# A change to a kernel

A Trainium2 kernel in Tile for eight cores. Each change is traced through the code before it is run; then its result is given, and at the end why.

## The inputs

From the reference program:

~~~python
D_MODEL = 1024
BATCH = 1
SEQ = 1024
DEPTH = 4
N_MIXERS = 3
BLOCK_Q = 128
EPS = 1e-6
GLA_HEADS = 4
GLA_KEY_DIM = D_MODEL // 2
GLA_VAL_DIM = D_MODEL
GLA_DK = GLA_KEY_DIM // GLA_HEADS
GLA_DV = GLA_VAL_DIM // GLA_HEADS
GLA_GATE_RANK = 16
GLA_GATE_NORMALIZER = 16.0
GLA_CHUNK = 64
GLA_IN = 2 * GLA_KEY_DIM + 2 * GLA_VAL_DIM + GLA_GATE_RANK
MLA_HEADS = 16
MLA_Q_RANK = 256
MLA_KV_RANK = 128
MLA_NOPE = 128
MLA_ROPE = 64
MLA_V = 128
MLA_WIDTH = MLA_HEADS * MLA_V
MLA_IN = MLA_Q_RANK + MLA_KV_RANK + MLA_ROPE + MLA_WIDTH
ROPE_THETA = 10000.0
SB_HEADS = 16
SB_HEAD_DIM = 64
SB_WIDTH = SB_HEADS * SB_HEAD_DIM
SB_IN = 4 * SB_WIDTH
N_GLA_LAYERS = (DEPTH + 2) // 3
N_MLA_LAYERS = (DEPTH + 1) // 3
N_SB_LAYERS = DEPTH // 3
kernel_name = "interleaved_gla_mla_stickbreaking_trunk"
_drawn_inputs = setup_float32
def setup_float32(seed: int = 0) -> dict:
    key = jax.random.key(0)
    ks = jax.random.split(key, 20)
    def w(k, shape, fan_in):
        return jax.random.normal(k, shape, jnp.float32) * (fan_in ** -0.5)
    def gain(k, shape):
        return 1.0 + 0.01 * jax.random.normal(k, shape, jnp.float32)
    nA, nB, nC = N_GLA_LAYERS, N_MLA_LAYERS, N_SB_LAYERS
    return {
        "x": jax.random.normal(ks[0], (BATCH, SEQ, D_MODEL), jnp.float32),
        "norm_g": gain(ks[1], (DEPTH, D_MODEL)),
        "final_g": gain(ks[2], (D_MODEL,)),
        "gla_w_in": w(ks[3], (nA, D_MODEL, GLA_IN), D_MODEL),
        "gla_w_gate2": w(ks[4], (nA, GLA_GATE_RANK, GLA_KEY_DIM), GLA_GATE_RANK),
        "gla_b_gate": 0.1 * jax.random.normal(ks[5], (nA, GLA_KEY_DIM), jnp.float32),
        "gla_norm_g": gain(ks[6], (nA, GLA_DV)),
        "gla_w_out": w(ks[7], (nA, GLA_VAL_DIM, D_MODEL), GLA_VAL_DIM),
        "mla_w_in": w(ks[8], (nB, D_MODEL, MLA_IN), D_MODEL),
        "mla_q_norm_g": gain(ks[9], (nB, MLA_Q_RANK)),
        "mla_kv_norm_g": gain(ks[10], (nB, MLA_KV_RANK)),
        "mla_w_uq": w(ks[11], (nB, MLA_Q_RANK, MLA_HEADS * (MLA_NOPE + MLA_ROPE)), MLA_Q_RANK),
        "mla_w_ukv": w(ks[12], (nB, MLA_KV_RANK, MLA_HEADS * (MLA_NOPE + MLA_V)), MLA_KV_RANK),
        "mla_w_out": w(ks[13], (nB, MLA_WIDTH, D_MODEL), MLA_WIDTH),
        "sb_w_in": w(ks[14], (nC, D_MODEL, SB_IN), D_MODEL),
        "sb_w_out": w(ks[15], (nC, SB_WIDTH, D_MODEL), SB_WIDTH),
    }
def setup_float32(seed=0):
    import zlib
    import numpy as np
    out = dict(_drawn_inputs(seed))
    spreads = {}
    factors = {'norm_g': 2.99,
     'final_g': 5.568,
     'gla_norm_g': 6.571,
     'mla_q_norm_g': 8.0,
     'mla_kv_norm_g': 8.0}
    for name, (base, spread) in spreads.items():
        noise = np.random.default_rng([zlib.crc32(name.encode()), seed]).standard_normal(out[name].shape)
        drawn = base * np.exp(spread * noise) if base else spread * noise
        out[name] = __import__('jax').numpy.asarray(drawn.astype(out[name].dtype))
    for name, factor in factors.items():
        out[name] = (out[name] * factor).astype(out[name].dtype)
    return out
def setup_inputs():
    return {k: jnp.asarray(v).astype(jnp.bfloat16) for k, v in setup_float32(0).items()}
~~~

## The kernel

This version passes the check below.

~~~python
import contextlib
import numpy as np
import ml_dtypes
import concourse.bass as bass
from concourse import mybir
DT = mybir.dt.bfloat16
H = mybir.dt.float16
F32 = mybir.dt.float32
AF = mybir.ActivationFunctionType
ALU = mybir.AluOpType
AX = mybir.AxisListType
G8 = [list(range(8))]
MESH = ("core_a", "core_b", "hbm")
EPS = 1e-6
NEG = -1e30
def input_shard_spec():
    return {
        "x": (None, MESH, None),
        "mla_w_uq": (None, None, MESH),
        "mla_w_ukv": (None, None, MESH),
    }
def _bf(a):
    return np.ascontiguousarray(a).astype(ml_dtypes.bfloat16)
def _consts():
    i = np.arange(128)
    s, t = i[:, None], i[None, :]
    ident = np.eye(128)
    mid = np.where(t < 64, 31, 95)
    m1 = -((s <= t).astype(np.float64) - (s <= mid)) / 16.0
    sv = i[:, None]
    m2 = -np.concatenate(
        [sv <= 31, sv <= 95, sv > 31, sv > 95, (sv > 31) & (sv <= 63), (sv > 63) & (sv <= 95), sv >= 0, sv < 0], axis=1
    ).astype(np.float64) / 16.0
    cm = (s <= t).astype(np.float64)
    mla_neg = np.where(t > s, NEG, 0.0)
    sb_neg = np.where(t <= s, NEG, 0.0)
    ntri = np.where(s >= t, -1.0, 0.0)
    nones = -np.ones((128, 128))
    mend = -(s > t).astype(np.float64) / 16.0
    packed = np.concatenate([ident, 0.5 * ident, m1, cm, mla_neg, sb_neg, ntri, nones, mend, m2], axis=1)
    pos = np.arange(1024, dtype=np.float64)
    inv = 10000.0 ** (-np.arange(0, 64, 2, dtype=np.float64) / 64)
    ang = pos[:, None] * inv[None, :]
    c, sn = np.cos(ang), np.sin(ang)
    c64 = np.concatenate([c, c], axis=1)
    s64 = np.concatenate([-sn, sn], axis=1)
    tab_tok = np.concatenate([c64, s64], axis=1)
    tab_t = 192.0 ** -0.5 * np.concatenate([np.tile(c64.T, (2, 1)), np.tile(s64.T, (2, 1))], axis=1)
    id16 = np.concatenate([ident, 0.5 * ident, 512.0 * ident, 8.0 * ident], axis=1)
    return _bf(packed), tab_tok.astype(np.float16), tab_t.astype(np.float16), id16.astype(np.float16)
class K:
    pass
def kernel(tc, ins, outs):
    nc = tc.nc
    with (
        tc.sbuf_pool(name="wts", bufs=1) as wp,
        tc.sbuf_pool(name="act", bufs=1) as ap,
        tc.sbuf_pool(name="work", bufs=2) as kp,
    ):
        ET = mybir.EngineType
        with tc.manual_schedule(engines={ET.PE, ET.Activation, ET.DVE, ET.Pool}):
            _build(tc, nc, ins, outs[0], wp, ap, kp)
def _build(tc, nc, ins, out, wp, ap, kp):
    packed, tab_tok, tab_t, id16 = _consts()
    d_id16 = nc.inline_tensor(id16, name="c_id16")
    d_pack = nc.inline_tensor(packed, name="c_pack")
    d_tok = nc.inline_tensor(tab_tok, name="c_tok")
    d_tabt = nc.inline_tensor(tab_t, name="c_tabt")
    pid = nc.sync.partition_id()
    cur = K()
    @contextlib.contextmanager
    def banks(n1, n2, ns=0):
        with tc.psum_pool(name="ps", bufs=1, reuse_waits="tile") as pp:
            cur.pp, cur.n1, cur.n2, cur.ns = pp, n1, n2, ns
            yield
    def b1(shape, dt=F32):
        return cur.pp.tile(shape, dt, name="b1", tag="b1", bufs=cur.n1)
    def bs(shape, dt=F32):
        return cur.pp.tile(shape, dt, name="bs", tag="bs", bufs=cur.ns)
    def b2(shape, dt=F32):
        return cur.pp.tile(shape, dt, name="b2", tag="b2", bufs=cur.n2)
    x = ap.tile([128, 1024], F32, name="x")
    dummy = ap.tile([128, 1], F32, name="dummy")
    dumo = ap.tile([128, 1], F32, name="dumo")
    nc.vector.memset(dummy[:], 0.0)
    def preload(func):
        nc.scalar.activation(dumo[:], dummy[:], func)
    preload(AF.Softplus)
    xb = kp.tile([128, 1024], DT, name="xb", tag="h", bufs=1)
    nc.sync.dma_start(out=xb[:], in_=ins["x"][0])
    cst = wp.tile([128, 1160], DT, name="cst")
    cst16 = wp.tile([128, 512], H, name="cst16")
    ident, _, m1, cm, mla_neg, sb_neg, ntri, nones, mend = (cst[:, 128 * i:128 * i + 128] for i in range(9))
    m2 = cst[:, 1152:1160]
    ident16, hident, xident, oident = (cst16[:, 128 * i:128 * i + 128] for i in range(4))
    inflight = []
    cfg = K()
    cfg.depth = 4
    def wload(out, in_):
        i = nc.sync.dma_start(out=out, in_=in_)
        if len(inflight) >= cfg.depth:
            tc.add_manual_dep(i.ins, inflight[-cfg.depth].ins.name,
                              mybir.DependencyInfo(mybir.DependencyClass.Sync, mybir.DependencyReason.DATA),
                              reason="bounded loads in flight")
        inflight.append(i)
        return i
    def bcast_row(src, n, name):
        t = wp.tile([128, n], DT, name=name)
        nc.sync.dma_start(out=t[:], in_=src.to_broadcast([128, n]))
        return t
    gB = [None] * 5
    def load_gain(i):
        src = ins["norm_g"][i:i + 1, :] if i < 4 else ins["final_g"][:].unsqueeze(0)
        t = wp.tile([128, 1024], DT, name="gain", tag="gain", bufs=2)
        (nc.sync.dma_start if i == 0 else wload)(out=t[:], in_=src.to_broadcast([128, 1024]))
        gB[i] = t
    def s2(i, shape, dt=DT):
        return kp.tile(shape, dt, name=f"s2_{i}", tag=f"s2_{i}", bufs=1)
    load_gain(0)
    nc.sync.dma_start(out=cst16[:], in_=d_id16[:, :])
    def load_gla(j, w):
        win = ins["gla_w_in"][j].rearrange("(k p) n -> p k n", p=128)
        w.a = wp.tile([128, 8, 16], DT, name="gla_a", tag="gla_a")
        small = nc.sync
        small.dma_start(out=w.a[:], in_=win[:, :, 3072:3088])
        w.g2 = wp.tile([17, 512], DT, name="gla_g2", tag="gla_g2")
        small.dma_start(out=w.g2[0:16], in_=ins["gla_w_gate2"][j])
        small.dma_start(out=w.g2[16:17], in_=ins["gla_b_gate"][j:j + 1, :])
        w.gn = wp.tile([128, 256], DT, name="gla_gn", tag="gla_gn")
        w.part = [None] * 4
        for i, lo, n in ((1, 512, 512), (2, 1024, 1024), (0, 0, 512), (3, 2048, 1024)):
            t = wp.tile([128, 8, n], DT, name=f"gla_w{i}", tag=f"gla_w{i}")
            st = 1024 // n
            for k in range(0, 8, st):
                wload(out=t[:, k:k + st], in_=win[:, k:k + st, lo:lo + n])
            w.part[i] = t
            if i == 1 and j == 0 or i == 3 and j == 1:
                if j == 0:
                    wload(out=cst[:], in_=d_pack[:, :])
                nc.sync.dma_start(out=w.gn[:], in_=ins["gla_norm_g"][j:j + 1, :].to_broadcast([128, 256]))
    def load_gla_out(w, j, tag_out):
        w.out = wp.tile([128, 8, 1024], DT, name="gla_out", tag=tag_out)
        wo = ins["gla_w_out"][j].rearrange("(k p) n -> p k n", p=128)
        for k in range(8):
            wload(out=w.out[:, k], in_=wo[:, k])
    def load_mla():
        w = K()
        win = ins["mla_w_in"][0].rearrange("(k p) n -> p k n", p=128)
        w.lat = wp.tile([128, 8, 512], DT, name="mla_lat", tag="mla_lat")
        for k in range(0, 8, 2):
            wload(out=w.lat[:, k:k + 2, 0:448], in_=win[:, k:k + 2, 0:448])
        w.uq = wp.tile([128, 2, 384], DT, name="mla_uq")
        wload(out=w.uq[:], in_=ins["mla_w_uq"][0].rearrange("(k p) n -> p k n", p=128))
        w.ukv = wp.tile([128, 512], DT, name="mla_ukv")
        nc.sync.dma_start(out=w.ukv[:], in_=ins["mla_w_ukv"][0])
        w.gq = bcast_row(ins["mla_q_norm_g"][0:1, :], 256, "gq")
        w.gkv = bcast_row(ins["mla_kv_norm_g"][0:1, :], 128, "gkv")
        w.tok = wp.tile([128, 128], H, name="tabtok")
        nc.sync.dma_start(out=w.tok[:], in_=d_tok[bass.ds(pid * 128, 128), :])
        w.tab = wp.tile([128, 2048], H, name="tabt")
        wload(out=w.tab[:], in_=d_tabt[:, :])
        w.g = []
        for i in range(2):
            t = wp.tile([128, 8, 1024], DT, name=f"mla_g{i}", tag=f"slotC{i}")
            for c in range(0, 1024, 512):
                for k in range(0, 8, 2):
                    wload(out=t[:, k:k + 2, c:c + 512],
                          in_=win[:, k:k + 2, 448 + 1024 * i + c:960 + 1024 * i + c])
            w.g.append(t)
        w.out = []
        wo = ins["mla_w_out"][0].rearrange("(k p) n -> p k n", p=128)
        for i in range(8):
            t = wp.tile([128, 2, 1024], DT, name=f"mla_out{i}", tag=f"slotD{i}")
            for k in range(2):
                wload(out=t[:, k], in_=wo[:, 2 * i + k])
            w.out.append(t)
        return w
    def mla_swaps(w):
        nc.gpsimd.tensor_copy(w.lat[:, :, 448:480], w.lat[:, :, 416:448])
        nc.gpsimd.tensor_copy(w.lat[:, :, 480:512], w.lat[:, :, 384:416])
        w.qr = wp.tile([128, 2, 128], DT, name="mla_qr")
        w.qs = wp.tile([128, 2, 128], DT, name="mla_qs")
        for h in range(2):
            o = 192 * h + 128
            nc.gpsimd.tensor_copy(w.qr[:, :, 64 * h:64 * h + 64], w.uq[:, :, o:o + 64])
            nc.gpsimd.tensor_copy(w.qs[:, :, 64 * h:64 * h + 32], w.uq[:, :, o + 32:o + 64])
            nc.gpsimd.tensor_copy(w.qs[:, :, 64 * h + 32:64 * h + 64], w.uq[:, :, o:o + 32])
    sbw = ins["sb_w_in"][0].rearrange("(k p) n -> p k n", p=128)
    def load_sb_qkv(w):
        def cols(dst, lo, n):
            st = 1024 // n
            for k in range(0, 8, st):
                wload(out=dst[:, k:k + st], in_=sbw[:, k:k + st, lo:lo + n])
        w.k = wp.tile([128, 8, 1024], DT, name="sb_k", tag="gla_w2")
        cols(w.k, 1024, 1024)
        w.q = wp.tile([128, 8, 1024], DT, name="sb_q", tag="gla_w3")
        cols(w.q, 0, 1024)
        w.v = []
        for i in range(2):
            w.v.append(wp.tile([128, 8, 512], DT, name=f"sb_v{i}", tag=f"gla_w{i}"))
            cols(w.v[i], 2048 + 512 * i, 512)
    def load_sb_g(w):
        w.g = wp.tile([128, 8, 1024], DT, name="sb_g", tag="slotC0")
        for k in range(8):
            wload(out=w.g[:, k], in_=sbw[:, k, 3072:4096])
    def load_sb_out(w):
        w.out = wp.tile([128, 8, 1024], DT, name="sb_out", tag="slotB")
        wo = ins["sb_w_out"][0].rearrange("(k p) n -> p k n", p=128)
        for k in range(8):
            wload(out=w.out[:, k], in_=wo[:, k])
    wg0 = K()
    load_gla(0, wg0)
    load_gla_out(wg0, 0, "slotB")
    cfg.depth = 3
    load_gain(1)
    wm = load_mla()
    ws = K()
    nhalf = ap.tile([128, 4], F32, name="nhalf")
    nc.vector.memset(nhalf[:], -0.5)
    SPL = [(0, 512), (512, 256), (768, 256)]
    def rstd_of(ssq, n, width):
        ms = kp.tile([128, n], F32, name="ms", tag="ms", bufs=4)
        nc.vector.tensor_scalar(ms[:], ssq, 1.0 / width, EPS, op0=ALU.mult, op1=ALU.add)
        r = kp.tile([128, n], F32, name="rstd", tag="rstd", bufs=4)
        nc.gpsimd.tensor_tensor(out=r[:], in0=ms[:], in1=nhalf[:, 0:n], op=ALU.pow)
        return r
    class Norm:
        def __init__(self, gb):
            self.gb = gb
            self.ssq = kp.tile([128, 3], F32, name="ssq", tag="ssq")
            self.xg = kp.tile([128, 1024], H, name="xg", tag="xg", bufs=1)
            self.junk = kp.tile([128, 512], DT, name="junk", tag="junk", bufs=1)
            self.part = kp.tile([128, 1], F32, name="part", tag="part")
        def piece(self, i, add):
            o, n = SPL[i]
            sl = slice(o, o + n)
            if add is not None:
                nc.vector.tensor_tensor(out=x[:, sl], in0=x[:, sl], in1=add, op=ALU.add)
                src = x[:, sl]
            else:
                src = xb[:, sl]
            nc.scalar.activation(self.junk[:, 0:n], src, AF.Square, accum_out=self.ssq[:, i:i + 1])
            if i == 2:
                nc.vector.scalar_tensor_tensor(out=self.part[:], in0=self.ssq[:, 0:1], scalar=1024.0 * EPS,
                                               in1=self.ssq[:, 1:2], op0=ALU.add, op1=ALU.add)
            nc.vector.scalar_tensor_tensor(out=self.xg[:, sl], in0=src, scalar=0.0625, in1=self.gb[:, sl],
                                           op0=ALU.mult, op1=ALU.mult)
        def rstd(self):
            ms = kp.tile([128, 1], F32, name="ms", tag="ms", bufs=4)
            nc.vector.tensor_tensor(out=ms[:], in0=self.ssq[:, 2:3], in1=self.part[:], op=ALU.add)
            r = kp.tile([128, 1], F32, name="rstd", tag="rstd", bufs=4)
            nc.gpsimd.tensor_tensor(out=r[:], in0=ms[:], in1=nhalf[:, 0:1], op=ALU.pow)
            return r
        def hT(self):
            r = self.rstd()
            dg = kp.tile([128, 128], H, name="ndg", tag="dg", bufs=4)
            nc.vector.tensor_scalar(dg[:], xident, r[:], None, op0=ALU.mult)
            hT = kp.tile([128, 8, 128], H, name="hT", tag="hT")
            for c in range(0, 8, 4):
                pt = b1([128, 4, 128])
                for i in range(4):
                    nc.tensor.matmul(pt[:, i], self.xg[:, 128 * (c + i):128 * (c + i) + 128], dg[:],
                                     start=True, stop=True)
                if c == 0:
                    nc.vector.tensor_copy(hT[:, c:c + 4], pt[:])
                else:
                    nc.scalar.copy(hT[:, c:c + 4], pt[:])
            return hT
    def transpose_to(dst, src, n):
        for c in range(0, n, 4):
            m = min(4, n - c)
            pt = b1([128, m, 128], H)
            for i in range(m):
                nc.tensor.transpose(pt[:, i], src[:, 128 * (c + i):128 * (c + i) + 128], ident16)
            if c % 8 == 0:
                nc.vector.tensor_copy(dst[:, c:c + m], pt[:])
            else:
                nc.scalar.copy(dst[:, c:c + m], pt[:])
    def out_proj(lhs, w, groups, gb):
        po = [b1([128, 512]) for _ in range(3)]
        last = groups[-1][-1]
        first = groups[0][0]
        nm = Norm(gb)
        for ks in groups:
            for i, (o, n) in enumerate(SPL):
                for k in ks:
                    nc.tensor.matmul(po[i][:, 0:n], lhs(k), w(k)[:, o:o + n], start=k == first, stop=k == last)
        for i, (o, n) in enumerate(SPL):
            nm.piece(i, po[i][:, 0:n])
        return nm
    def gla(nm, w, gb, hook=None):
        alT = kp.tile([17, 128], H, name="alT", tag="alT", bufs=1)
        at = s2(14, [128, 4, 128], H)
        snd2 = s2(8, [128, 8, 128], H)
        nc.gpsimd.memset(alT[:], 1.0)
        nc.gpsimd.memset(at[64:128, :, 0:64], 0.0)
        nc.gpsimd.memset(snd2[:, 0], 0.0)
        hT = nm.hT()
        pa = b1([16, 128])
        for k in range(8):
            nc.tensor.matmul(pa[:], w.a[:, k], hT[:, k], start=k == 0, stop=k == 7)
        nc.vector.tensor_copy(alT[0:16], pa[:])
        pk = b1([128, 512])
        for k in range(2):
            nc.tensor.matmul(pk[:], hT[:, k], w.part[1][:, k], start=k == 0, stop=False)
        pz = b1([128, 512])
        nc.tensor.matmul(pz[:], alT[:], w.g2[:], start=True, stop=True)
        sp = s2(10, [128, 512], H)
        nc.scalar.activation(sp[:], pz[:], AF.Softplus, scale=-1.0)
        for k in range(2, 8):
            nc.tensor.matmul(pk[:], hT[:, k], w.part[1][:, k], start=False, stop=k == 7)
        pv = [b1([128, 512]) for _ in range(2)]
        v = s2(3, [128, 1024], H)
        def vproj(c):
            for k in range(8):
                nc.tensor.matmul(pv[c][:], hT[:, k], w.part[2][:, k, 512 * c:512 * c + 512],
                                 start=k == 0, stop=k == 7)
            nc.scalar.copy(v[:, 512 * c:512 * c + 512], pv[c][:])
        pd = b1([128, 512])
        for k in range(4):
            nc.tensor.matmul(pv[0][:], hT[:, k], w.part[2][:, k, 0:512], start=k == 0, stop=False)
        nc.tensor.matmul(pd[:], mend, sp[:], start=True, stop=True)
        paux = b1([128, 4, 8])
        for h in range(4):
            nc.tensor.matmul(paux[:, h], sp[:, 128 * h:128 * h + 128], m2, start=True, stop=True)
        for k in range(4, 8):
            nc.tensor.matmul(pv[0][:], hT[:, k], w.part[2][:, k, 0:512], start=False, stop=k == 7)
        ed = s2(1, [128, 512], F32)
        nc.scalar.activation(ed[:], pd[:], AF.Exp)
        eaux = kp.tile([128, 4, 8], F32, name="eaux", tag="eaux", bufs=1)
        nc.scalar.activation(eaux[:], paux[:], AF.Exp)
        kdec = s2(11, [128, 512], H)
        nc.vector.tensor_tensor(out=kdec[:], in0=pk[:], in1=ed[:], op=ALU.mult)
        nc.scalar.copy(v[:, 0:512], pv[0][:])
        snd = s2(6, [128, 8, 65], F32)
        rcv = s2(7, [128, 8, 65], F32)
        sndb, rcvb = snd.bitcast(H), rcv.bitcast(H)
        nc.vector.tensor_copy(
            snd[:, :, 64:65].rearrange("p (h e) o -> p h e o", e=2),
            eaux[:, :, 6:7].unsqueeze(2).to_broadcast([128, 4, 2, 1]))
        vproj(1)
        pkv = [b1([128, 2, 256]) for _ in range(2)]
        for h in range(4):
            nc.tensor.matmul(pkv[h // 2][:, h % 2], kdec[:, 128 * h:128 * h + 128], v[:, 256 * h:256 * h + 256],
                             start=True, stop=True)
        nc.vector.tensor_copy(sndb[:, 0:4, 0:128], pkv[0][:].rearrange("p h (e c) -> p (h e) c", e=2))
        nc.scalar.copy(sndb[:, 4:8, 0:128], pkv[1][:].rearrange("p h (e c) -> p (h e) c", e=2))
        with tc.collective(replica_groups=G8, shared_outs=[rcv[:]], sems=1) as cc:
            n = cc.remote_dma_broadcast_einops(rcv[:], snd[:], remote_sem=cc.sems[0], rearrange="R p S c -> S p R c")
            cc.wait_inc(cc.sems[0], n, acquire=[rcv[:]])
        pc = b1([128, 4, 128])
        for h in range(4):
            nc.tensor.matmul(pc[:, h], sp[:, 128 * h:128 * h + 128], m1, start=True, stop=True)
        cq = s2(0, [128, 4, 128], F32)
        nc.vector.tensor_scalar(cq[:], pc[:], 42.0, -42.0, op0=ALU.min, op1=ALU.max)
        em = s2(1, [128, 4, 128], F32)
        ep = s2(2, [128, 4, 128], F32)
        nc.scalar.activation(em[:], cq[:], AF.Exp, scale=-1.0)
        nc.scalar.activation(ep[:], cq[:], AF.Exp)
        pkT, pqT = b1([128, 4, 128]), b1([128, 4, 128])
        for i, p in ((1, pkT), (0, pqT)):
            for h in range(4):
                for k in range(8):
                    nc.tensor.matmul(p[:, h], w.part[i][:, k, 128 * h:128 * h + 128], hT[:, k],
                                     start=k == 0, stop=k == 7)
        kf = s2(16, [128, 4, 128], F32)
        nc.vector.tensor_tensor(out=kf[:], in0=pkT[:], in1=em[:], op=ALU.mult)
        khi = s2(0, [128, 2, 4, 128])
        klo = s2(17, [128, 2, 4, 128])
        nc.scalar.copy(khi[:, 0], kf[:])
        nc.gpsimd.tensor_tensor(out=klo[:, 0], in0=kf[:], in1=khi[:, 0], op=ALU.subtract)
        kx = s2(12, [128, 2, 4, 64], H)
        nc.vector.tensor_tensor(out=kx[:, 0], in0=kf[:, :, 0:64],
                                in1=eaux[:, :, 4:5].to_broadcast([128, 4, 64]), op=ALU.mult)
        sin = s2(9, [128, 8, 128], H)
        nc.vector.tensor_copy(snd2[:, 1], rcvb[:, 0, 0:128])
        for r in range(2, 8):
            for e in range(2):
                sl = slice(64 * e, 64 * e + 64)
                nc.vector.scalar_tensor_tensor(out=snd2[:, r, sl], in0=snd2[:, r - 1, sl],
                                               scalar=rcv[:, r - 1, 64:65], in1=rcvb[:, r - 1, sl],
                                               op0=ALU.mult, op1=ALU.add)
        with tc.collective(replica_groups=G8, shared_outs=[sin[:]], sems=1) as cc:
            n = cc.remote_dma_broadcast_einops(sin[:], snd2[:], remote_sem=cc.sems[0], rearrange="R p S c -> S p R c")
            cc.wait_inc(cc.sems[0], n, acquire=[sin[:]])
        qf = s2(1, [128, 4, 128], F32)
        nc.vector.scalar_tensor_tensor(out=qf[:], in0=pqT[:], scalar=128.0 ** -0.5, in1=ep[:],
                                       op0=ALU.mult, op1=ALU.mult)
        nc.scalar.copy(khi[:, 1], qf[:])
        nc.vector.tensor_tensor(out=klo[:, 1], in0=qf[:], in1=khi[:, 1], op=ALU.subtract)
        nc.gpsimd.tensor_tensor(out=kx[:, 1], in0=qf[:, :, 64:128],
                                in1=eaux[:, :, 5:6].to_broadcast([128, 4, 64]), op=ALU.mult)
        qt = s2(15, [128, 4, 128], H)
        nc.gpsimd.tensor_tensor(out=qt[:].rearrange("p h (e t) -> p h e t", e=2),
                                in0=qf[:].rearrange("p h (e t) -> p h e t", e=2),
                                in1=eaux[:, :, 0:2].unsqueeze(3).to_broadcast([128, 4, 2, 64]), op=ALU.mult)
        sgT = s2(4, [128, 8, 128], H)
        def gate(c):
            pg = b1([128, 4, 128])
            for i in range(4):
                m = c + i
                for k in range(8):
                    nc.tensor.matmul(pg[:, i], w.part[3][:, k, 128 * m:128 * m + 128], hT[:, k],
                                     start=k == 0, stop=k == 7)
            th = s2(5, [128, 4, 128], H) if c == 0 else s2(11, [128, 4, 128], H)
            nc.scalar.activation(th[:], pg[:], AF.Tanh, scale=0.5)
            return th, pg
        def gate_end(c, tp):
            nc.vector.scalar_tensor_tensor(out=sgT[:, c:c + 4], in0=tp[0][:], scalar=1.0, in1=tp[1][:],
                                           op0=ALU.add, op1=ALU.mult)
        g0 = gate(0)
        pat = b1([128, 4, 128])
        for h in range(4):
            for e in range(2):
                sl = slice(64 * e, 64 * e + 64)
                trip = [(khi, khi), (klo, khi), (khi, klo)]
                for i, (ka, qa) in enumerate(trip):
                    nc.tensor.matmul(pat[sl, h, sl], ka[:, 0, h, sl], qa[:, 1, h, sl], start=i == 0, stop=i == 2)
        for h in range(4):
            nc.tensor.matmul(pat[0:64, h, 64:128], kx[:, 0, h], kx[:, 1, h], start=True, stop=True)
        nc.scalar.copy(at[0:64, :, 64:128], pat[0:64, :, 64:128])
        for e in range(2):
            sl = slice(64 * e, 64 * e + 64)
            nc.vector.tensor_tensor(out=at[sl, :, sl], in0=pat[sl, :, sl],
                                    in1=cm[sl, sl].unsqueeze(1).to_broadcast([64, 4, 64]), op=ALU.mult)
        po = [b1([128, 2, 256]) for _ in range(2)]
        for h in range(4):
            p = po[h // 2][:, h % 2]
            nc.tensor.matmul(p, at[:, h], v[:, 256 * h:256 * h + 256], start=True, stop=False)
            nc.tensor.matmul(p, qt[:, h], sin[:, 2 * h:2 * h + 2].rearrange("p a b -> p (a b)"),
                             start=False, stop=True)
        gssq = kp.tile([128, 4], F32, name="gssq", tag="gssq")
        junk = kp.tile([128, 256], DT, name="gjunk", tag="gjunk", bufs=1)
        og = s2(2, [128, 1024], H)
        ogT = kp.tile([128, 8, 128], H, name="ogT", tag="hT")
        rs = []
        gate_end(0, g0)
        for b in range(2):
            for h in (2 * b, 2 * b + 1):
                nc.scalar.activation(junk[:], po[b][:, h % 2], AF.Square, accum_out=gssq[:, h:h + 1])
            nc.vector.scalar_tensor_tensor(out=og[:, 512 * b:512 * b + 512].rearrange("p (a c) -> p a c", a=2),
                                           in0=po[b][:], scalar=0.0625,
                                           in1=w.gn[:].unsqueeze(1).to_broadcast([128, 2, 256]),
                                           op0=ALU.mult, op1=ALU.mult)
            rs.append(rstd_of(gssq[:, 2 * b:2 * b + 2], 2, 256.0))
        dgs = []
        for h in range(4):
            dg = kp.tile([128, 128], H, name="odg", tag="dg", bufs=4)
            nc.vector.tensor_scalar(dg[:], oident, rs[h // 2][:, h % 2:h % 2 + 1], None, op0=ALU.mult)
            dgs.append(dg)
        g4 = gate(4)
        if hook:
            hook()
        pts = [b1([128, 4, 128]) for _ in range(2)]
        for k in range(8):
            nc.tensor.matmul(pts[k // 4][:, k % 4], og[:, 128 * k:128 * k + 128], dgs[k // 2][:], start=True, stop=True)
        for b in range(2):
            if b == 1:
                gate_end(4, g4)
            nc.vector.tensor_tensor(out=ogT[:, 4 * b:4 * b + 4], in0=pts[b][:], in1=sgT[:, 4 * b:4 * b + 4], op=ALU.mult)
        return out_proj(lambda k: ogT[:, k], lambda k: w.out[:, k], [list(range(8))], gb)
    def gate_T(hT, wgt, c, dst):
        pg = b1([128, 4, 128])
        for i in range(4):
            for k in range(8):
                nc.tensor.matmul(pg[:, i], wgt[:, k, 128 * (c + i):128 * (c + i) + 128], hT[:, k],
                                 start=k == 0, stop=k == 7)
        th = s2(11 + (c // 4) % 2, [128, 4, 128], H)
        nc.scalar.activation(th[:], pg[:], AF.Tanh, scale=0.5)
        def end():
            nc.vector.scalar_tensor_tensor(out=dst, in0=th[:], scalar=1.0, in1=pg[:], op0=ALU.add, op1=ALU.mult)
        return end
    def mla(nm, w):
        hT = nm.hT()
        latT = wp.tile([128, 4, 8, 128], H, name="latT", tag="slotB")
        lat = kp.tile([128, 512], H, name="lat", tag="s2_7", bufs=1)
        lsnd = kp.tile([128, 4, 128], H, name="lsnd", tag="s2_8", bufs=1)
        plA, plB = b1([128, 256]), b1([128, 256])
        for p, o in ((plA, 256), (plB, 0)):
            for k in range(8):
                nc.tensor.matmul(p[:], hT[:, k], w.lat[:, k, o:o + 256], start=k == 0, stop=k == 7)
        junk = kp.tile([128, 256], DT, name="gjunk", tag="gjunk", bufs=1)
        t1 = kp.tile([128, 64], F32, name="t1", tag="t1", bufs=1)
        t2 = kp.tile([128, 64], F32, name="t2", tag="t2", bufs=1)
        ssq = kp.tile([128, 2], F32, name="lssq", tag="lssq")
        nc.scalar.activation(junk[:, 0:128], plA[:, 0:128], AF.Square, accum_out=ssq[:, 1:2])
        nc.scalar.activation(junk[:], plB[:], AF.Square, accum_out=ssq[:, 0:1])
        nc.vector.tensor_tensor(out=t1[:], in0=plA[:, 128:192], in1=w.tok[:, 0:64], op=ALU.mult)
        rA = rstd_of(ssq[:, 1:2], 1, 128.0)
        nc.vector.tensor_tensor(out=t2[:], in0=plA[:, 192:256], in1=w.tok[:, 64:128], op=ALU.mult)
        for i in range(2):
            nc.vector.tensor_tensor(out=lat[:, 384 + 64 * i:448 + 64 * i], in0=t1[:], in1=t2[:], op=ALU.add)
        rB = rstd_of(ssq[:, 0:1], 1, 256.0)
        nc.vector.scalar_tensor_tensor(out=lat[:, 256:384], in0=plA[:, 0:128], scalar=rA[:], in1=w.gkv[:],
                                       op0=ALU.mult, op1=ALU.mult)
        nc.vector.scalar_tensor_tensor(out=lat[:, 0:256], in0=plB[:], scalar=rB[:], in1=w.gq[:],
                                       op0=ALU.mult, op1=ALU.mult)
        sgT = [s2(15 + i, [128, 8, 128], H) for i in range(2)]
        g0 = gate_T(hT, w.g[0], 0, sgT[0][:, 0:4])
        for a in (1, 0):
            pt = b2([128, 2, 128], H)
            for i in range(2):
                o = 256 * a + 128 * i
                nc.tensor.transpose(pt[:, i], lat[:, o:o + 128], ident16)
            if a:
                nc.scalar.copy(lsnd[:, 2:4], pt[:])
            else:
                nc.vector.tensor_copy(lsnd[:, 0:2], pt[:])
        with tc.collective(replica_groups=G8, shared_outs=[latT[:]], sems=2) as cc:
            for i in (1, 0):
                n = cc.remote_dma_broadcast_einops(latT[:, 2 * i:2 * i + 2], lsnd[:, 2 * i:2 * i + 2],
                                                   remote_sem=cc.sems[i], repeat="R p k t -> S p k R t")
            for i in (1, 0):
                cc.wait_inc(cc.sems[i], n, acquire=[latT[:, 2 * i:2 * i + 2]])
        g0()
        gate_T(hT, w.g[0], 4, sgT[0][:, 4:8])()
        lt = latT[:].rearrange("p k r t -> p k (r t)")
        qn = [s2(h, [128, 1024], H) for h in range(2)]
        kn = [s2(2 + h, [128, 1024], H) for h in range(2)]
        qr = [s2(4, [128, 1024], H), s2(17, [128, 1024], H)]
        nc.gpsimd.memset(qr[0][64:128], 0.0)
        nc.gpsimd.memset(qr[1][0:64], 0.0)
        vv = [s2(13 + i, [128, 4, 256], H) for i in range(2)]
        wv = w.ukv[:].rearrange("p (h x) -> p h x", h=2)[:, :, 128:256]
        def kproj(h):
            p = b2([128, 1024])
            for c in range(2):
                nc.tensor.matmul(p[:, 512 * c:512 * c + 512], w.ukv[:, 256 * h:256 * h + 128],
                                 lt[:, 2, 512 * c:512 * c + 512], start=True, stop=True)
            nc.scalar.copy(kn[h][:], p[:])
        def vproj(c):
            p = b2([128, 4, 256])
            for i in range(4):
                nc.tensor.matmul(p[:, i].rearrange("p (h x) -> p h x", h=2),
                                 lt[:, 2, 512 * c + 128 * i:512 * c + 128 * i + 128], wv, start=True, stop=True)
            nc.vector.tensor_copy(vv[c][:], p[:])
        def qproj(h):
            p = b2([128, 1024])
            for c in range(2):
                for k in range(2):
                    nc.tensor.matmul(p[:, 512 * c:512 * c + 512], w.uq[:, k, 192 * h:192 * h + 128],
                                     lt[:, k, 512 * c:512 * c + 512], start=k == 0, stop=k == 1)
            nc.scalar.mul(qn[h][:], p[:], 192.0 ** -0.5)
        def qrope(c):
            sl = slice(512 * c, 512 * c + 512)
            ta = s2(5, [128, 512], H)
            tb = s2(6, [128, 512], H)
            for dst, wt, off in ((ta, w.qr, 0), (tb, w.qs, 1024)):
                p = b1([128, 512])
                for k in range(2):
                    nc.tensor.matmul(p[:], wt[:, k], lt[:, k, sl], start=k == 0, stop=k == 1)
                nc.vector.tensor_tensor(out=dst[:], in0=p[:], in1=w.tab[:, off + 512 * c:off + 512 * c + 512], op=ALU.mult)
            for h in range(2):
                hs = slice(64 * h, 64 * h + 64)
                nc.vector.tensor_tensor(out=qr[h][hs, sl], in0=ta[hs], in1=tb[hs], op=ALU.add)
        kproj(0)
        vproj(1)
        kproj(1)
        vproj(0)
        load_sb_g(ws)
        qrope(1)
        qproj(0)
        qrope(0)
        rec, osnds = [], []
        for h in range(2):
            osnds.append(s2(9 + 2 * h, [128, 8, 128], H))
            rec.append(s2(10 + 2 * h, [128, 8, 128], H))
        units = [(h, i) for h in range(2) for i in (7, 3, 6, 2, 5, 1, 4, 0)]
        NU = len(units)
        st = [K() for _ in units]
        def scores(u):
            h, i = units[u]
            nk = 128 * (i + 1)
            qs = slice(128 * i, 128 * i + 128)
            ps = st[u].ps = b2([128, 1024]) if i > 3 else bs([128, 512])
            for c in range(0, nk, 512):
                e = min(nk, c + 512)
                nc.tensor.matmul(ps[:, c:e], qn[h][:, qs], kn[h][:, c:e], start=True, stop=False)
                nc.tensor.matmul(ps[:, c:e], qr[h][:, qs], lt[:, 3, c:e], start=False, stop=e != nk)
            nc.tensor.matmul(ps[:, nk - 128:nk], ident, mla_neg, start=False, stop=True)
        def rowmax(u):
            nk = 128 * (units[u][1] + 1)
            st[u].nb = kp.tile([128, 1], F32, name="nb", tag="nb", bufs=4)
            nc.vector.tensor_reduce(st[u].nb[:], st[u].ps[:, 0:nk], axis=AX.X, op=ALU.max, negate=True)
        def expu(u):
            i = units[u][1]
            nk = 128 * (i + 1)
            st[u].pe = s2(5 + u % 2, [128, 1024], H)
            ls = st[u].ls = kp.tile([128, 1], F32, name="ls", tag="ls", bufs=4)
            nc.scalar.activation(st[u].pe[:, 0:nk], st[u].ps[:, 0:nk], AF.Exp, bias=st[u].nb[:], accum_out=ls[:])
        def diag(u):
            rc = kp.tile([128, 1], F32, name="rc", tag="rc", bufs=4)
            nc.vector.reciprocal(rc[:], st[u].ls[:])
            st[u].dg = kp.tile([128, 128], H, name="dg", tag="dg", bufs=4)
            nc.vector.tensor_scalar(st[u].dg[:], hident, rc[:], None, op0=ALU.mult)
        def ptrans(u):
            i = units[u][1]
            st[u].pt = []
            for c in range(0, i + 1, 4):
                m = min(4, i + 1 - c)
                p = b1([128, 4, 128])
                for jj in range(m):
                    nc.tensor.matmul(p[:, jj], st[u].pe[:, 128 * (c + jj):128 * (c + jj) + 128], st[u].dg[:],
                                     start=True, stop=True)
                st[u].pt.append((c, m, p))
            st[u].ptt = s2(7 + u % 2, [128, 8, 128], H)
            for c, m, p in st[u].pt:
                if c == 0:
                    nc.scalar.copy(st[u].ptt[:, c:c + m], p[:, 0:m])
                else:
                    nc.vector.tensor_copy(st[u].ptt[:, c:c + m], p[:, 0:m])
        def pv(u):
            h, i = units[u]
            pot = b1([128, 128])
            for j in range(i + 1):
                nc.tensor.matmul(pot[:], vv[j // 4][:, j % 4, 128 * h:128 * h + 128], st[u].ptt[:, j],
                                 start=j == 0, stop=j == i)
            if i >= 4:
                nc.scalar.copy(osnds[h][:, i], pot[:])
            else:
                nc.vector.tensor_copy(osnds[h][:, i], pot[:])
            if i == 0:
                with tc.collective(replica_groups=G8, shared_outs=[rec[h][:]], sems=1) as cc:
                    n = cc.remote_dma_broadcast_einops(rec[h][:], osnds[h][:], remote_sem=cc.sems[0],
                                                       rearrange="R p S t -> S p R t")
                    cc.wait_inc(cc.sems[0], n, acquire=[rec[h][:]])
        def gated(h):
            for i in range(2):
                nc.vector.tensor_tensor(out=rec[h][:, 4 * i:4 * i + 4], in0=rec[h][:, 4 * i:4 * i + 4],
                                        in1=sgT[i][:].rearrange("p (r h) t -> p r h t", h=2)[:, :, h], op=ALU.mult)
        def gate_1(m):
            pg = b1([128, 128])
            for k in range(8):
                nc.tensor.matmul(pg[:], w.g[1][:, k, 128 * m:128 * m + 128], hT[:, k], start=k == 0, stop=k == 7)
            th = kp.tile([128, 128], H, name="th1", tag="th1")
            def end():
                nc.scalar.activation(th[:], pg[:], AF.Tanh, scale=0.5)
                nc.vector.scalar_tensor_tensor(out=sgT[1][:, m], in0=th[:], scalar=1.0, in1=pg[:],
                                               op0=ALU.add, op1=ALU.mult)
            return end
        for u in range(2):
            scores(u)
            rowmax(u)
        qproj(1)
        for u in range(NU + 2):
            big = u % 2 == 0
            if u < NU:
                expu(u)
            if big and u + 2 < NU:
                scores(u + 2)
            if u < NU:
                diag(u)
            if big and u + 2 < NU:
                rowmax(u + 2)
            if 0 <= u - 1 < NU:
                ptrans(u - 1)
            if not big and u < NU:
                g_end = gate_1(u // 2)
            if 0 <= u - 2 < NU:
                pv(u - 2)
            if not big and u + 2 < NU:
                scores(u + 2)
                rowmax(u + 2)
            if not big and u < NU:
                g_end()
        gated(0)
        return rec, gated
    def mla_out(w, rec, gated, gb):
        load_sb_out(ws)
        load_gla_out(wg1, 1, "slotC1")
        gated(1)
        ks = [2 * r + h for h in range(2) for r in range(8)]
        return out_proj(lambda k: rec[k % 2][:, k // 2], lambda k: w.out[k // 2][:, k % 2], [ks[:8], ks[8:]], gb)
    def sbk(nm, w, gb):
        hT = nm.hT()
        rk, rq, rv = s2(3, [128, 8, 128], H), s2(2, [128, 8, 128], H), s2(13, [128, 8, 128], H)
        def exchange(dst, src):
            with tc.collective(replica_groups=G8, shared_outs=[dst[:]], sems=1) as cc:
                n = cc.remote_dma_broadcast_einops(dst[:], src[:], remote_sem=cc.sems[0], rearrange="R p S t -> S p R t")
                cc.wait_inc(cc.sems[0], n, acquire=[dst[:]])
        for dst, wt, tag, scale in ((rk, w.k, 4, 1.0), (rq, w.q, 14, 0.125)):
            snd = s2(tag, [128, 8, 128], H)
            for c in (0, 4):
                p = b1([128, 4, 128])
                for i in range(4):
                    for k in range(8):
                        nc.tensor.matmul(p[:, i], wt[:, k, 128 * (c + i):128 * (c + i) + 128], hT[:, k],
                                         start=k == 0, stop=k == 7)
                if c == 0:
                    nc.scalar.mul(snd[:, c:c + 4], p[:], scale)
                else:
                    nc.vector.tensor_scalar(snd[:, c:c + 4], p[:], scale, None, op0=ALU.mult)
            exchange(dst, snd)
        snd = s2(16, [128, 8, 128], H)
        for c in range(2):
            p = b1([128, 512])
            for k in range(8):
                nc.tensor.matmul(p[:], hT[:, k], w.v[c][:, k], start=k == 0, stop=k == 7)
            if c == 0:
                nc.scalar.copy(snd[:, 0:4], p[:].rearrange("p (a b) -> p a b", a=4))
            else:
                nc.vector.tensor_copy(snd[:, 4:8], p[:].rearrange("p (a b) -> p a b", a=4))
        exchange(rv, snd)
        load_gla(1, wg1)
        kT, qT = rk[:].rearrange("p r t -> p (r t)"), rq[:].rearrange("p r t -> p (r t)")
        vv = rv
        sgT = s2(15, [128, 8, 128], H)
        preload(AF.Softplus)
        sps = [[None] * 8 for _ in range(2)]
        acc = [[None] * 8 for _ in range(2)]
        for h in range(2):
            groups = [(0, 1), (2, 3, 4), (5, 6, 7)]
            for gi, g in enumerate(groups):
                n = sum(1024 - 128 * j for j in g)
                t = wp.tile([128, n], H, name=f"sp{h}{gi}", tag=f"slotD{4 + 2 * h + gi}") if gi < 2 else s2(h, [128, n], H)
                o = 0
                for j in g:
                    sps[h][j] = t[:, o:o + 1024 - 128 * j]
                    o += 1024 - 128 * j
            for gi, g in enumerate([(0, 1), (2, 3, 4, 5, 6)]):
                n = sum(896 - 128 * j for j in g)
                t = wp.tile([128, n], H, name=f"acc{h}{gi}", tag=f"slotD{2 * h + gi}")
                o = 0
                for j in g:
                    acc[h][j] = t[:, o:o + 896 - 128 * j]
                    o += 896 - 128 * j
        def chunks(j):
            lo = 128 * j
            return [(lo, 512), (512, 1024)] if lo < 512 else [(lo, 1024)]
        def scores(j, c, e, stop):
            pss = [b1([128, 512]) for _ in range(2)]
            diag = c == 128 * j
            for h in range(2):
                hs = slice(64 * h, 64 * h + 64)
                nc.tensor.matmul(pss[h][:, 0:e - c], kT[hs, 128 * j:128 * j + 128], qT[hs, c:e],
                                 start=True, stop=stop and not diag)
            if diag:
                for h in range(2):
                    nc.tensor.matmul(pss[h][:, 0:128], ident, sb_neg, start=False, stop=stop)
            return pss
        for j in range(7, -1, -1):
            lo = 128 * j
            for c, e in chunks(j):
                pss = scores(j, c, e, True)
                for h in range(2):
                    nc.scalar.activation(sps[h][j][:, c - lo:e - lo], pss[h][:, 0:e - c], AF.Softplus)
            if j < 7:
                for h in range(2):
                    nc.gpsimd.tensor_copy(acc[h][j][:, 0:128], sps[h][j + 1][:, 0:128])
                    if j < 6:
                        nc.vector.tensor_tensor(out=acc[h][j][:, 128:], in0=sps[h][j + 1][:, 128:],
                                                in1=acc[h][j + 1], op=ALU.add)
        gate_T(hT, w.g, 0, sgT[:, 0:4])()
        pot = b2([128, 1024])
        pairs = [(j, c, e) for j in range(8) for c, e in chunks(j)]
        def full_scores(j, c, e):
            lo = 128 * j
            pss = scores(j, c, e, False)
            accl = max(c, lo + 128)
            has = j < 7 and accl < e
            for h in range(2):
                nc.tensor.matmul(pss[h][:, 0:e - c], ntri, sps[h][j][:, c - lo:e - lo], start=False, stop=not has)
            if has:
                for h in range(2):
                    nc.tensor.matmul(pss[h][:, accl - c:e - c], nones, acc[h][j][:, accl - lo - 128:e - lo - 128],
                                     start=False, stop=True)
            return pss
        AHEAD = 2
        queue = [full_scores(*p) for p in pairs[:AHEAD]]
        for u, (j, c, e) in enumerate(pairs):
            pss = queue.pop(0)
            aT = [s2(5 + 2 * h + u % 2, [128, 512], H) for h in range(2)]
            for h in range(2):
                nc.scalar.activation(aT[h][:, 0:e - c], pss[h][:, 0:e - c], AF.Exp)
            if u + AHEAD < len(pairs):
                queue.append(full_scores(*pairs[u + AHEAD]))
            for h in range(2):
                nc.tensor.matmul(pot[64 * h:64 * h + 64, c:e], vv[:, j, 64 * h:64 * h + 64], aT[h][:, 0:e - c],
                                 start=j == 0, stop=j == (3 if e == 512 else 7))
        osnd = s2(9, [128, 8, 128], H)
        orcv = s2(10, [128, 8, 128], H)
        for c in range(2):
            nc.vector.tensor_scalar(osnd[:, 4 * c:4 * c + 4],
                                    pot[:, 512 * c:512 * c + 512].rearrange("p (a b) -> p a b", a=4),
                                    0.5, None, op0=ALU.mult)
        with tc.collective(replica_groups=G8, shared_outs=[orcv[:]], sems=1) as cc:
            n = cc.remote_dma_broadcast_einops(orcv[:], osnd[:], remote_sem=cc.sems[0], rearrange="R p S t -> S p R t")
            cc.wait_inc(cc.sems[0], n, acquire=[orcv[:]])
        gate_T(hT, w.g, 4, sgT[:, 4:8])()
        ogT = kp.tile([128, 8, 128], H, name="sogT", tag="hT")
        for c in (0, 4):
            nc.vector.tensor_tensor(out=ogT[:, c:c + 4], in0=orcv[:, c:c + 4], in1=sgT[:, c:c + 4], op=ALU.mult)
        return out_proj(lambda k: ogT[:, k], lambda k: w.out[:, k], [list(range(8))], gb)
    nm = Norm(gB[0])
    for i in range(3):
        nm.piece(i, None)
    nc.gpsimd.tensor_copy(x[:], xb[:])
    with banks(8, 0):
        load_gain(2)
        nm = gla(nm, wg0, gB[1], lambda: mla_swaps(wm))
    load_gain(3)
    load_sb_qkv(ws)
    wg1 = K()
    with banks(3, 2, 1):
        rec, gated = mla(nm, wm)
    with banks(8, 0):
        nm = mla_out(wm, rec, gated, gB[2])
    load_gain(4)
    with banks(6, 1):
        nm = sbk(nm, ws, gB[3])
    preload(AF.Softplus)
    with banks(8, 0):
        nm = gla(nm, wg1, gB[4])
    r = nm.rstd()
    y = kp.tile([128, 1024], DT, name="y", tag="h", bufs=1)
    nc.vector.tensor_scalar(y[:], nm.xg[:], r[:], 512.0, op0=ALU.mult, op1=ALU.mult)
    ya = [wp.tile([128, 8, 256], DT, name=f"ya{i}", tag=f"slotD{i}") for i in range(4)]
    with tc.collective(replica_groups=G8, shared_outs=[t[:] for t in ya], sems=4) as cc:
        for i in range(4):
            n = cc.remote_dma_broadcast_einops(ya[i][:], y[:, 256 * i:256 * i + 256], remote_sem=cc.sems[i],
                                               repeat="R p c -> S p R c")
        for i in range(4):
            cc.wait_inc(cc.sems[i], n, acquire=[ya[i][:]])
    for i in range(4):
        nc.sync.dma_start(out=out[0].rearrange("(r p) c -> p r c", p=128)[:, :, 256 * i:256 * i + 256], in_=ya[i][:])
~~~

## The check

Each version is built for the chip and then run in the instruction-level simulator with its race detector on. The run must end, and the outputs must be finite and agree with the reference within bounds. A version can fail by a data race, a semaphore race, a deadlock, NaN or inf, wrong values, a read of memory that it has not written, or a refusal by the build. The simulator fills memory that was never written with NaN and refuses most reads of bytes that still belong to an earlier tile. Tile gives a tile its slot at its first write; tiles of one tag take their slots in the order in which the code first writes them, while other ready work may be reordered; a deadlock over slots is found when the kernel is built.

## Change 1, to the kernel above

~~~diff
--- before.py
+++ after.py
@@ -3,6 +3,8 @@
 import ml_dtypes
 import concourse.bass as bass
 from concourse import mybir
+from concourse.libnrt import PhysicalAddress, get_dma_mask_from_physical
+from concourse.replica_groups import logical_to_physical_core_id
 DT = mybir.dt.bfloat16
 H = mybir.dt.float16
 F32 = mybir.dt.float32
@@ -814,12 +816,19 @@
     r = nm.rstd()
     y = kp.tile([128, 1024], DT, name="y", tag="h", bufs=1)
     nc.vector.tensor_scalar(y[:], nm.xg[:], r[:], 512.0, op0=ALU.mult, op1=ALU.mult)
-    ya = [wp.tile([128, 8, 256], DT, name=f"ya{i}", tag=f"slotD{i}") for i in range(4)]
-    with tc.collective(replica_groups=G8, shared_outs=[t[:] for t in ya], sems=4) as cc:
-        for i in range(4):
-            n = cc.remote_dma_broadcast_einops(ya[i][:], y[:, 256 * i:256 * i + 256], remote_sem=cc.sems[i],
-                                               repeat="R p c -> S p R c")
-        for i in range(4):
-            cc.wait_inc(cc.sems[i], n, acquire=[ya[i][:]])
-    for i in range(4):
-        nc.sync.dma_start(out=out[0].rearrange("(r p) c -> p r c", p=128)[:, :, 256 * i:256 * i + 256], in_=ya[i][:])
+    ya = wp.tile([128, 8, 1024], DT, name="ya", tag="slotC0")
+    with tc.collective(replica_groups=G8, shared_outs=[ya[:]], sems=1) as cc:
+        for arm in tc.SwitchCoreId([mybir.EngineType.Pool], n=512):
+            rank = arm.logical % 8
+            chip = arm.logical - rank
+            phys = [logical_to_physical_core_id(chip + r, arm.node_id_4) for r in range(8)]
+            masks = [get_dma_mask_from_physical(p, phys[0]) for p in phys]
+            to = PhysicalAddress.from_phys(phys[0], node_id=arm.node_id_4)
+            cc.remote_dma(ya[:, rank], y[:], remote_sem=cc.sems[0], pid=to.pnc, routing_id=to.rid,
+                          dma_engine_mask=masks[rank])
+            if rank == 0:
+                cc.wait_inc(cc.sems[0], sum(bin(m).count("1") for m in masks), acquire=[ya[:]])
+    with tc.If(pid == 0):
+      for i in range(4):
+        nc.sync.dma_start(out=out[0, 256 * i:256 * i + 256].rearrange("(r p) c -> p r c", p=128),
+                          in_=ya[:, 2 * i:2 * i + 2])
~~~

### Trace

1. The diff, in order.
   - The imports add `PhysicalAddress`, `get_dma_mask_from_physical` and `logical_to_physical_core_id`.
   - Four `ya` tiles [128, 8, 256] under `slotD0` to `slotD3` become one [128, 8, 1024] under `slotC0`.
   - The collective goes from 4 semaphores and einops broadcasts to 1 semaphore, with `cc.remote_dma` inside `tc.SwitchCoreId` on Pool. All sends target `phys[0]`, and the wait sits in the rank 0 arm.
   - The output DMAs go under `tc.If(pid == 0)` and are cut by rows: `out[0, 256*i:256*i+256]` from `ya[:, 2*i:2*i+2]`.

2. Names. `mybir` is already imported, so `mybir.EngineType.Pool` resolves (`kernel` uses `ET = mybir.EngineType`). `pid = nc.sync.partition_id()` is set in `_build` before this code and lives in the same function. It is a sync-engine value, already used in an offset: `d_tok[bass.ds(pid * 128, 128), :]`. The conditional holds only `nc.sync.dma_start`, so the engine that branches on it is the engine holding the value. Does `pid == 0` build a runtime comparison? The documented form is `tc.If(rv < n)`. Equality is not printed, so this leaves a small build risk.

3. Slot and space. `slotC0` held `mla_g0`, [128, 8, 1024] bf16, 8*1024*2 = 16384 bytes per partition. Then it held `sb_g`, also 16384. `ya` has the same shape and 16384 bytes, so the tag does not grow. `slotD0` to `slotD3` were sized by `mla_out`, 2*1024*2 = 4096, and stay so. No pool total rises.

4. Is `slotC0` free when `ya` is written? The readers of `sb_g` are `gate_T(hT, w.g, 0, ...)` and `gate_T(hT, w.g, 4, ...)` in `sbk`, both before the last `gla`. The first-write order of the tag is `mla_g0`, `sb_g`, `ya`, one slot, and each holder's reads precede the next in code. No cycle arises from the tag: the `sb_g` readers need `hT` and weights, none of which depends on `ya`.

5. Could a peer write core 0's `ya` while core 0's PE still reads `sb_g`? The tile is named in `shared_outs=[ya[:]]`, as every earlier exchange names its receive buffer. Peers wait for a collective's ready signals, and core 0's signal hangs on its own slot being released. The data adds a second chain: core 0's `sb_g` reads feed its `orcv` gating, `x` and its last `gla`. A peer's final `y` needs core 0's `snd` of that last `gla`, because the rcv exchange waits for all eight. Core 0 sends it only after `hT` of that layer, which needs `out_proj` of `sbk`, which needs both gates. The reads are therefore finished before any peer can own a finished `y`. That line closes the race by data alone.

6. Shapes of the sends. `y` is [128, 1024] bf16. `ya[:, rank]` is [128, 1024], bf16, with `rank` a Python integer per arm.
   - Core 0: rank 0, writes bytes 0..2047 of each partition's `ya`.
   - Core 3: rank 3, writes bytes 6144..8191.
   - Core 7: rank 7, writes bytes 14336..16383.
   
   The eight ranges are disjoint and cover 16384 bytes, so no byte is left unwritten and none is written twice on core 0.

7. Semaphore count. Each sender uses `masks[rank]`, the mask computed from its physical core to `phys[0]`. Core 0 waits for `sum(bin(m).count("1") for m in masks)` over the same list of eight masks. The DMA page of the Trainium skill says each participating engine posts a +1 after its own data. If a masked remote DMA posts one increment per engine in the mask, sender r adds popcount(masks[r]) and the sum is exactly the total. Only the full total meets the wait, so no subset of senders can pass it early. The increment rule of `cc.remote_dma` itself is not printed; a different rule would mean a hang or an early wait.

8. Who waits, and who need not? Only rank 0's arm has `cc.wait_inc`. On cores 1 to 7 `cc.sems[0]` receives nothing from any send, since every send goes to `phys[0]`. On core 0, Pool issues its own send first and then waits. The seven peers send without waiting for core 0's data, so there is no cycle. Pool has no later work that another engine needs.

9. Source lifetime. `y` has tag `h`, shared with `xb`, and is the last tile of the tag. Nothing overwrites `y` while a send is in flight. Its write is on DVE and its reader is the Pool-issued send; Tile tracks that edge. `xb` was last read by `nc.gpsimd.tensor_copy(x[:], xb[:])` and the first norm, long before.

10. Output mapping. `out[0, 256*i:256*i+256].rearrange("(r p) c -> p r c", p=128)` gives [128, 2, 1024].
    - i=0: rows 0..255 from `ya[:, 0:2]`.
    - i=1: rows 256..511 from `ya[:, 2:4]`.
    - i=3: rows 768..1023 from `ya[:, 6:8]`.
    
    Row 128*r + p comes from partition p of rank r. That matches the input shard: `x` is split on its sequence axis over the mesh, and the earlier code used the same `(r p)`. The source slice runs over partitions in dim 0 and 2048 contiguous elements per partition. The read follows the acquire `acquire=[ya[:]]`, a dependency from Pool to sync that Tile turns into a semaphore. On cores 1 to 7 the branch is not taken, so their unwritten `ya` is not read.

11. Does the check need `out` on cores 1 to 7? The earlier code gathered everything on every core and every core wrote the full output. Now only core 0 writes. If each core has its own `out` and all eight are compared, seven stay unwritten and read as NaN. If one core's copy is read, core 0's is complete. `input_shard_spec` names inputs only, and the lines that collect the output are left out. This place cannot be closed from the printed code.

12. Does the arm's rank agree with `pid`? `rank = arm.logical % 8` picks row block and receiver, while `pid == 0` picks the writer. `pid` already selects rotary rows `pid * 128`, matching the sequence shard, and `G8` lists 0 to 7. With logical ids starting at a multiple of 8, rank 0 and pid 0 are the same core.

13. Weighing. Space, slot order, data order, coverage, counts and row mapping all come out consistent. The riskiest new access is the peers' write into core 0's `ya` over the old `sb_g` bytes; it is closed by `shared_outs=[ya[:]]` and by the data chain through the last `gla`. Two things stay open. The larger is the unwritten output on cores 1 to 7, which would show as NaN. The smaller is the legality of the hand-built remote send and the equality condition. The consistent handling of a core 0 gather leans towards a pass, with NaN in the output as the first alternative.

Verdict before the run: it passes the check (chance of passing: 56 in 100).

### Result

The version passed the check.

## Why change 1 passed

A near version read memory that it had not written, or went out of bounds:

~~~text
concourse.bass_interp.WorkerFailure: Worker process crashed during simulation: 3 (exit code 1), 4 (exit code 1), 6 (exit code 1), 7 (exit code 1), 8 (exit code 1)
Worker 3 raised RuntimeError: Attempt to read data for sbuf tensor ya_2654 (id: 349) accessed memory that's potentially conflicting with
- sb_g_868 (line 205, id: 122)
(The other workers' errors are in this exception's `raised`, and on stderr.)
~~~

From that version to this one:

~~~diff
--- before.py
+++ after.py
@@ -829,5 +829,6 @@
             if rank == 0:
                 cc.wait_inc(cc.sems[0], sum(bin(m).count("1") for m in masks), acquire=[ya[:]])
-    for i in range(4):
+    with tc.If(pid == 0):
+      for i in range(4):
         nc.sync.dma_start(out=out[0, 256 * i:256 * i + 256].rearrange("(r p) c -> p r c", p=128),
                           in_=ya[:, 2 * i:2 * i + 2])
~~~

The easiest place to break was the read of `ya` on the seven cores that receive nothing. Every send goes to `phys[0]`, so only core 0's `ya` in `slotC0` is filled, and the only announcement, `cc.wait_inc(...)` with `acquire=[ya[:]]`, stands under `if rank == 0:`. On the other cores those bytes still belong to the slot's earlier holder, `sb_g`.

The line that keeps it right is `with tc.If(pid == 0):` around the output loop: on cores 1 to 7 the `nc.sync.dma_start` reading `ya[:, 2 * i:2 * i + 2]` is not executed. The near version differs only in lacking that line. Its message reports worker 3 reading `ya_2654` over `sb_g_868`, and lists workers 3, 4, 6, 7 and 8 as crashed, the stale read that the guard prevents.

On core 0 the eight slices `ya[:, rank]` cover all 16384 bytes per partition. The count declared is the sum of the bits of the eight masks, and each sender passes its own `masks[rank]`, so the reads after the join, which wait for the largest count announced in any arm, follow all eight sends. The row mapping `(r p)` with `ya[:, 2 * i:2 * i + 2]` puts rank r at rows 128r to 128r+127. The pass shows that core 0's copy of `out` satisfies the check.

On a chip. No chip run of this version is shown, and a pass in the simulator leaves that open.

The trace in hindsight. The forecast was right. Step 10 decided it: "On cores 1 to 7 the branch is not taken, so their unwritten `ya` is not read."

Step 8 is false in "Pool issues its own send first and then waits": `cc.wait_inc` executes nothing by default and holds no engine; it makes later accesses of `ya` wait for the count. Its conclusion of no cycle stands. Step 10 is false for the same reason in "a dependency from Pool to sync": the output DMAs on core 0 wait for the count of `cc.sems[0]` itself, not for Pool.

Step 7 rested on an unprinted increment rule and step 12 on unprinted core numbering. The pass settles both in the simulator, along with step 2's `pid == 0` and step 11's doubt about the unwritten `out` on cores 1 to 7. Step 13 named the write into `ya` as the riskiest access; the near run shows that the read on the non-receiving cores was at least as exposed.

To carry over. When an exchange to all cores becomes a gather to one, check that every later read of the receive buffer is confined to the receiving core, because on the others the slot still holds its previous tile.
